# Feed-forward blocks: RMS scale of the up product deferred to the residual update after the down projection

A Trainium2 kernel in raw Bass, reviewed for correctness before it was run.

## The reference

~~~python
import jax, jax.numpy as jnp
from jax import lax
import numpy as np
D_MODEL = 1024
BATCH = 1
SEQ = 512
DEPTH = 2
DEC_BATCH = 8
DEC_SEQ = 1
PAST_LEN = 2048
PAGE_SIZE = 128
N_MIXERS = 2
N_HEADS = 8
QK_NOPE_DIM = 128
QK_ROPE_DIM = 64
QK_HEAD_DIM = QK_NOPE_DIM + QK_ROPE_DIM
V_HEAD_DIM = 128
Q_LORA_RANK = D_MODEL // 2
KV_LORA_RANK = D_MODEL // 4
ROPE_THETA = 10000.0
CONV_WIDTH = 3
D_FF = 2816
EPS = 1e-6
Q_BLOCK = 128
ATTN_SCALE = QK_HEAD_DIM ** -0.5
kernel_name = "hybrid_mla_shortconv_macaron_step"
def rmsnorm(x, g):
    xf = x.astype(jnp.float32)
    inv = lax.rsqrt(jnp.mean(xf * xf, axis=-1, keepdims=True) + EPS)
    return (xf * inv).astype(x.dtype) * g
def rope(x, pos):
    half = QK_ROPE_DIM // 2
    inv_freq = ROPE_THETA ** (-jnp.arange(half, dtype=jnp.float32) / half)
    ang = pos.astype(jnp.float32)[:, None] * inv_freq[None, :]
    shape = (ang.shape[0],) + (1,) * (x.ndim - 3) + (half,)
    cos = jnp.cos(ang).reshape(shape)
    sin = jnp.sin(ang).reshape(shape)
    x1 = x[..., :half].astype(jnp.float32)
    x2 = x[..., half:].astype(jnp.float32)
    return jnp.concatenate([x1 * cos - x2 * sin, x1 * sin + x2 * cos], axis=-1).astype(x.dtype)
def swiglu(h, wg, wu, wd):
    return (jax.nn.silu(h @ wg) * (h @ wu)) @ wd
def mla_project(h, pos, w_dq, q_a_norm, w_uq, w_dkv, kv_a_norm, q_norm):
    cq = rmsnorm(h @ w_dq, q_a_norm)
    q = jnp.einsum('btr,rhd->bthd', cq, w_uq)
    q = jnp.concatenate([q[..., :QK_NOPE_DIM], rope(q[..., QK_NOPE_DIM:], pos)], axis=-1)
    q = rmsnorm(q, q_norm)
    kv = h @ w_dkv
    lat = rmsnorm(kv[..., :KV_LORA_RANK], kv_a_norm)
    kr = rope(kv[..., KV_LORA_RANK:], pos)
    return q, lat, kr
def mla_keys(lat, kr, w_uk, k_norm):
    k_nope = jnp.einsum('...c,chd->...hd', lat, w_uk)
    k_rope = jnp.broadcast_to(kr[..., None, :], k_nope.shape[:-1] + (QK_ROPE_DIM,))
    return rmsnorm(jnp.concatenate([k_nope, k_rope], axis=-1), k_norm)
def mla_prompt(h, w_dq, q_a_norm, w_uq, w_dkv, kv_a_norm, q_norm, k_norm, w_uk, w_uv, w_o):
    b, s, _ = h.shape
    pos = jnp.arange(s, dtype=jnp.int32)
    q, lat, kr = mla_project(h, pos, w_dq, q_a_norm, w_uq, w_dkv, kv_a_norm, q_norm)
    k = mla_keys(lat, kr, w_uk, k_norm)
    v = jnp.einsum('bsc,chd->bshd', lat, w_uv)
    nb = s // Q_BLOCK
    kpos = jnp.arange(s, dtype=jnp.int32)
    def attend_block(args):
        qb, blk = args
        sc = jnp.einsum('bqhd,bkhd->bhqk', qb, k).astype(jnp.float32) * ATTN_SCALE
        qpos = blk * Q_BLOCK + jnp.arange(Q_BLOCK, dtype=jnp.int32)
        sc = jnp.where(kpos[None, :] <= qpos[:, None], sc, -jnp.inf)
        p = jax.nn.softmax(sc, axis=-1).astype(v.dtype)
        return jnp.einsum('bhqk,bkhd->bqhd', p, v)
    qblocks = q.reshape(b, nb, Q_BLOCK, N_HEADS, QK_HEAD_DIM).transpose(1, 0, 2, 3, 4)
    o = lax.map(attend_block, (qblocks, jnp.arange(nb, dtype=jnp.int32)))
    o = o.transpose(1, 0, 2, 3, 4).reshape(b, s, N_HEADS, V_HEAD_DIM)
    return jnp.einsum('bshv,hvd->bsd', o, w_o), lat, kr
def mla_sample(h, cache_latent, cache_krope, page_table,
               w_dq, q_a_norm, w_uq, w_dkv, kv_a_norm, q_norm, k_norm, w_uk, w_uv, w_o):
    ds = h.shape[1]
    pos = PAST_LEN + jnp.arange(ds, dtype=jnp.int32)
    q, lat_new, kr_new = mla_project(h, pos, w_dq, q_a_norm, w_uq, w_dkv, kv_a_norm, q_norm)
    kpos = jnp.arange(PAST_LEN + ds, dtype=jnp.int32)
    qpos = PAST_LEN + jnp.arange(ds, dtype=jnp.int32)
    mask = kpos[None, :] <= qpos[:, None]
    def one_seq(args):
        qs, pages, ln, kn = args
        lat_all = jnp.concatenate([cache_latent[pages].reshape(PAST_LEN, KV_LORA_RANK), ln], axis=0)
        kr_all = jnp.concatenate([cache_krope[pages].reshape(PAST_LEN, QK_ROPE_DIM), kn], axis=0)
        k = mla_keys(lat_all, kr_all, w_uk, k_norm)
        sc = jnp.einsum('qhd,khd->hqk', qs, k).astype(jnp.float32) * ATTN_SCALE
        sc = jnp.where(mask[None], sc, -jnp.inf)
        p = jax.nn.softmax(sc, axis=-1).astype(lat_all.dtype)
        o_lat = jnp.einsum('hqk,kc->qhc', p, lat_all)
        return jnp.einsum('qhc,chd->qhd', o_lat, w_uv)
    o = lax.map(one_seq, (q, page_table, lat_new, kr_new))
    return jnp.einsum('bshv,hvd->bsd', o, w_o), lat_new, kr_new
def short_conv(h, buf, w_conv_in, conv_w, w_conv_out):
    t = h.shape[1]
    bcx = h @ w_conv_in
    gb = bcx[..., :D_MODEL]
    gc = bcx[..., D_MODEL:2 * D_MODEL]
    xv = bcx[..., 2 * D_MODEL:]
    u = gc * xv
    u_ext = jnp.concatenate([buf, u], axis=1)
    y = sum(conv_w[j] * u_ext[:, j:j + t] for j in range(CONV_WIDTH))
    return (gb * y) @ w_conv_out, u_ext[:, -(CONV_WIDTH - 1):]
def setup_inputs(seed: int = 0) -> dict:
    key = jax.random.key(seed)
    ks = iter(jax.random.split(key, 40))
    f32 = jnp.float32
    def w(shape, fan_in):
        return jax.random.normal(next(ks), shape, f32) * (fan_in ** -0.5)
    def gain(shape):
        return 1.0 + 0.05 * jax.random.normal(next(ks), shape, f32)
    n_pages = PAST_LEN // PAGE_SIZE
    n_used = DEC_BATCH * n_pages
    n_pool = (n_used * 5) // 4
    x_prompt = jax.random.normal(next(ks), (BATCH, SEQ, D_MODEL), f32)
    x_sample = jax.random.normal(next(ks), (DEC_BATCH, DEC_SEQ, D_MODEL), f32)
    cache_latent = jax.random.normal(next(ks), (n_pool, PAGE_SIZE, KV_LORA_RANK), f32)
    cache_krope = jax.random.normal(next(ks), (n_pool, PAGE_SIZE, QK_ROPE_DIM), f32)
    state_conv = jax.random.normal(next(ks), (DEC_BATCH, CONV_WIDTH - 1, D_MODEL), f32)
    page_table = jax.random.permutation(next(ks), n_pool)[:n_used].reshape(DEC_BATCH, n_pages).astype(jnp.int32)
    return {
        "x_prompt": x_prompt, "x_sample": x_sample,
        "cache_latent": cache_latent, "cache_krope": cache_krope, "state_conv": state_conv,
        "page_table": page_table,
        "norm_ffn1": gain((DEPTH, D_MODEL)),
        "w_ffn1_gate": w((DEPTH, D_MODEL, D_FF), D_MODEL),
        "w_ffn1_up": w((DEPTH, D_MODEL, D_FF), D_MODEL),
        "w_ffn1_down": w((DEPTH, D_FF, D_MODEL), D_FF),
        "norm_mix": gain((DEPTH, D_MODEL)),
        "norm_ffn2": gain((DEPTH, D_MODEL)),
        "w_ffn2_gate": w((DEPTH, D_MODEL, D_FF), D_MODEL),
        "w_ffn2_up": w((DEPTH, D_MODEL, D_FF), D_MODEL),
        "w_ffn2_down": w((DEPTH, D_FF, D_MODEL), D_FF),
        "w_dq": w((D_MODEL, Q_LORA_RANK), D_MODEL),
        "q_a_norm": gain((Q_LORA_RANK,)),
        "w_uq": w((Q_LORA_RANK, N_HEADS, QK_HEAD_DIM), Q_LORA_RANK),
        "w_dkv": w((D_MODEL, KV_LORA_RANK + QK_ROPE_DIM), D_MODEL),
        "kv_a_norm": gain((KV_LORA_RANK,)),
        "q_norm": gain((QK_HEAD_DIM,)),
        "k_norm": gain((QK_HEAD_DIM,)),
        "w_uk": w((KV_LORA_RANK, N_HEADS, QK_NOPE_DIM), KV_LORA_RANK),
        "w_uv": w((KV_LORA_RANK, N_HEADS, V_HEAD_DIM), KV_LORA_RANK),
        "w_o_attn": w((N_HEADS, V_HEAD_DIM, D_MODEL), N_HEADS * V_HEAD_DIM),
        "w_conv_in": w((D_MODEL, 3 * D_MODEL), D_MODEL),
        "conv_w": w((CONV_WIDTH, D_MODEL), CONV_WIDTH),
        "w_conv_out": w((D_MODEL, D_MODEL), D_MODEL),
    }
def reference(x_prompt, x_sample, cache_latent, cache_krope, state_conv, page_table,
              norm_ffn1, w_ffn1_gate, w_ffn1_up, w_ffn1_down, norm_mix, norm_ffn2,
              w_ffn2_gate, w_ffn2_up, w_ffn2_down,
              w_dq, q_a_norm, w_uq, w_dkv, kv_a_norm, q_norm, k_norm, w_uk, w_uv, w_o_attn,
              w_conv_in, conv_w, w_conv_out):
    xp, xs = x_prompt, x_sample
    mla_w = (w_dq, q_a_norm, w_uq, w_dkv, kv_a_norm, q_norm, k_norm, w_uk, w_uv, w_o_attn)
    for i in range(DEPTH):
        xp = xp + 0.5 * swiglu(rmsnorm(xp, norm_ffn1[i]), w_ffn1_gate[i], w_ffn1_up[i], w_ffn1_down[i])
        xs = xs + 0.5 * swiglu(rmsnorm(xs, norm_ffn1[i]), w_ffn1_gate[i], w_ffn1_up[i], w_ffn1_down[i])
        hp = rmsnorm(xp, norm_mix[i])
        hs = rmsnorm(xs, norm_mix[i])
        if i % N_MIXERS == 0:
            mp, lat_p, kr_p = mla_prompt(hp, *mla_w)
            ms, lat_s, kr_s = mla_sample(hs, cache_latent, cache_krope, page_table, *mla_w)
        else:
            zero_buf = jnp.zeros((hp.shape[0], CONV_WIDTH - 1, D_MODEL), hp.dtype)
            mp, conv_p = short_conv(hp, zero_buf, w_conv_in, conv_w, w_conv_out)
            ms, conv_s = short_conv(hs, state_conv, w_conv_in, conv_w, w_conv_out)
        xp = xp + mp
        xs = xs + ms
        xp = xp + 0.5 * swiglu(rmsnorm(xp, norm_ffn2[i]), w_ffn2_gate[i], w_ffn2_up[i], w_ffn2_down[i])
        xs = xs + 0.5 * swiglu(rmsnorm(xs, norm_ffn2[i]), w_ffn2_gate[i], w_ffn2_up[i], w_ffn2_down[i])
    return (xp, xs, lat_p, kr_p, conv_p, lat_s, kr_s, conv_s)
_drawn_inputs = setup_inputs
def setup_inputs(seed=0):
    import zlib
    import numpy as np
    out = dict(_drawn_inputs(seed))
    spreads = {}
    factors = {'q_a_norm': 5.504, 'q_norm': 5.68, 'k_norm': 5.401}
    for name, (base, spread) in spreads.items():
        noise = np.random.default_rng([zlib.crc32(name.encode()), seed]).standard_normal(out[name].shape)
        drawn = base * np.exp(spread * noise) if base else spread * noise
        out[name] = __import__('jax').numpy.asarray(drawn.astype(out[name].dtype))
    for name, factor in factors.items():
        out[name] = (out[name] * factor).astype(out[name].dtype)
    return out
~~~

## The kernel before

This version passed the check below.

Parts that the change does not touch are left out, as marked.

~~~python
from contextlib import ExitStack
import numpy as np
import concourse.bass as bass
from concourse import mybir
F32 = mybir.dt.float32
F32R = mybir.dt.float32r
I32 = mybir.dt.int32
ALU = mybir.AluOpType
ACT = mybir.ActivationFunctionType
AX = mybir.AxisListType
P = 128
D = 1024
KD = D // P
SEQ = 512
QT = SEQ // P
DEC = 8
T = SEQ + DEC
HALF = T // 2
FF = 2816
NF = FF // P
H = 8
NOPE = 128
ROPE = 64
RH = ROPE // 2
HD = NOPE + ROPE
VD = 128
QR = 512
KQ = QR // P
CL = 256
KC = CL // P
PAST = 2048
PAGE = 128
PAGES = PAST // PAGE
POOL = 160
EPS = 1e-6
ATTN_SCALE = HD ** -0.5
THETA = 10000.0
NEG = -1e30
CONV = 3
RAW = 4
UC = 1024
CHUNK = NF // 2
DOWN = (4, CHUNK - 4)
PAIRS = CHUNK // 2
STEPS = 12
ADDS = 7
KH = KD // 2
W = UC // 2
NT = QT + 1
ROW = CL + 2 + ROPE
ONE = CL
KR = CL + 2
QUAD = 32
GROUPS = P // QUAD
XHALF = D // 2
XG, XS = 0, 72
# ... lines 57 to 78 left out
def build(nc, a, out, stages=("ffn0", "mla", "ffn1", "ffn2", "conv", "ffn3")):
    ctx = ExitStack()
    with ctx:
        def sb(name, shape, dt=F32, scope=ctx):
            return scope.enter_context(nc.sbuf_tensor(name, shape, dt))
        def sem(name):
            return ctx.enter_context(nc.semaphore(name))
        ps = ctx.enter_context(nc.psum_tensor("ps", [P, 8, 512], F32))
# ... lines 87 to 110 left out
        with ExitStack() as z:
# ... lines 112 to 115 left out
            z.enter_context(nc.sbuf_tensor("sqb_space", [P, 8 * T], F32))
            k_nat = sb("k_nat", [P, QT, H * NOPE], F32, z)
        ctx.enter_context(nc.sbuf_tensor("h_space", [P, 2 * KD * T], F32))
# ... lines 119 to 148 left out
        with ExitStack() as m:
# ... lines 150 to 156 left out
            m.enter_context(nc.sbuf_tensor("q_space", [P, 3 * H // 2 * T], F32))
# ... lines 158 to 198 left out
            m.enter_context(nc.sbuf_tensor("k_space", [P, (3 * H // 2 + 8) * SEQ], F32))
# ... lines 200 to 214 left out
            m.enter_context(nc.sbuf_tensor("late_space", [P, 6 * T * 2 + KC * H * NOPE], F32))
# ... lines 216 to 229 left out
            rs = sb("rs", [P, QT * H], F32, m)
            kr_newT = sb("kr_newT", [ROPE, DEC], F32, m)
            gainq = sb("gainq", [P, KQ + 4], F32, m)
            gqc = sb("gqc", [P, 2], F32, m)
        weights_in = [sem(f"weights_in{i}") for i in range(RAW)]
        unit_hi_made, unit_lo_made, unit_used = sem("unit_hi_made"), sem("unit_lo_made"), sem("unit_used")
        part_hi_made, part_lo_made, part_used = sem("part_hi_made"), sem("part_lo_made"), sem("part_used")
        sums_made, kept, added = sem("sums_made"), sem("kept"), sem("added")
        x_part = sem("x_part")
        mix_dve, mix_act, mix_ready = sem("mix_dve"), sem("mix_act"), sem("mix_ready")
        x_in, small_in, consts_made = [sem("x_in0"), sem("x_in1")], sem("small_in"), sem("consts_made")
        xt_made, gains_made, small_T, xs_made = sem("xt_made"), sem("gains_made"), sem("small_T"), sem("xs_made")
        GAINS_T, STATE_T, TAIL_T = 1, 2, 3
        more_in, h_dec_made = sem("more_in"), sem("h_dec_made")
        XS_COPIED, XS_ROUNDED = 1, 2
        x_ready, hh_made, sq_made = sem("x_ready"), sem("hh_made"), sem("sq_made")
        h_ready, acc_done, acc_cleared = sem("h_ready"), sem("acc_done"), sem("acc_cleared")
        stats_made, ms_made, recip_made, inv_made = sem("stats_made"), sem("ms_made"), sem("recip_made"), sem("inv_made")
        gate_scaled, silu_made, up_scaled = sem("gate_scaled"), sem("silu_made"), sem("up_scaled")
        hid_made, hid_hi_made, hid_done = sem("hid_made"), sem("hid_hi_made"), sem("hid_done")
        y_turned, y_copied, y_out = sem("y_turned"), [sem("y_copied_dve"), sem("y_copied_act")], [sem("y_out0"), sem("y_out1")]
        dve_step, pool_step = sem("dve_step"), sem("pool_step")
        stores, rows_out = sem("stores"), sem("rows_out")
        rows_in, wu_in, kv_nat_made = (
            sem("rows_in"), sem("wu_in"), sem("kv_nat_made"))
        WUK_IN, WUV_IN = 16, 32
        SUMS_COPIED, KR_NEW_COPIED = 1, 2
        latn_made, tv_made, tv_hi_made, tv_lo_made = (
            sem("latn_made"), sem("tv_made"), sem("tv_hi_made"), sem("tv_lo_made"))
        kr_made, job_read, turned, k_post_made = (
            sem("kr_made"), sem("job_read"), sem("turned"), sem("k_post_made"))
        row_rec, row_root, ksum_made = (
            sem("row_rec"), sem("row_root"), sem("ksum_made"))
        wuk_turned, wukT_made, qa_heads = (
            sem("wuk_turned"), sem("wukT_made"), sem("qa_heads"))
        qa_hi_made, qa_made, s_new_raw, s_new_read = (
            sem("qa_hi_made"), sem("qa_made"), sem("s_new_raw"), sem("s_new_read"))
# ... lines 267 to 297 left out
        CONSTS_MADE, STATE_COPIED = 1, 2
# ... lines 299 to 304 left out
        ALL = ("ffn0", "mla", "ffn1", "ffn2", "conv", "ffn3")
        GAIN = [ALL.index(s) for s in stages]
        FFN_NORM = [stages.index(f"ffn{i}") if f"ffn{i}" in stages else None for i in range(4)]
        MLA_NORM, CONV_NORM = (stages.index(s) if s in stages else None for s in ("mla", "conv"))
        ROW_USE = {}
        CQ, KV, UQ, UK, UV, WO = 0, 4, 8, 14, 16, 18
        plan, u = [], 0
        PLAIN = 2 + len(DOWN) * KD
        NU = {"ffn": 2 * PLAIN, "mla": 26, "conv": 4 * KD}
# ... lines 314 to 318 left out
        LAST_UNIT = u
        MIXED = {n: (0, 1, 2) if n and stages[n - 1][:3] == "ffn" else ()
# ... lines 321 to 324 left out
        Unit.in_parts = tuple(u0 + UQ + j for s, u0 in plan if s == "mla" for j in range(6))
        def slot(s):
            return ps[:, 2 * s:2 * s + 2, 0:HALF]
        def two(ap):
            return ap.rearrange("p (b n) -> p b n", b=2)
        def load_unit(sp, un, src, n, shape):
            if not (isinstance(un.n, int) and un.n < RAW):
                sp.wait_ge(unit_lo_made, un.n - RAW + 1)
            dst = raw[:, un.slot, 0:n].rearrange("p (k c) -> p k c", k=shape)
            sp.dma_start(dst, src).then_inc(weights_in[un.slot], 16)
        def split_hi(act, un, n=UC, dst=None):
            act.wait_ge(weights_in[un.slot], 16 * (un.turn + 1 + un.more))
            if not (isinstance(un.n, int) and un.n < 2):
                act.wait_ge(unit_used, un.n - 1)
            src = raw[:, un.slot, 0:n]
            if dst is not None:
                src = src.rearrange("p (k c) -> p k c", k=KC)
            nc.scalar.copy(w_hi[:, un.half, 0:n] if dst is None else dst, src).then_inc(unit_hi_made, 1)
        def split_lo(dve, un, n=UC, dst=None):
            dve.wait_ge(unit_hi_made, un.n + 1)
            src = raw[:, un.slot, 0:n]
# ... lines 346 to 361 left out
        def w_unit(un, k, n=P):
            return w_hi[:, un.half, k * n:(k + 1) * n], w_lo[:, un.half, k * n:(k + 1) * n]
        def publish_act(act, n, k, middle=None):
            act.wait_ge(gains_made, 1)
            act.wait_ge(x_ready, KD * n + k + 1)
            nc.scalar.activation(cols(own_h(n)[0], k * T, T), cols(xT, k * T, T), ACT.Copy,
                                 scale=cols(gain, KD * GAIN[n] + k, 1)).then_inc(hh_made, 1)
# ... lines 369 to 373 left out
            nc.scalar.activation(sq[:], cols(xT, k * T, T), ACT.Square).then_inc(sq_made, 1)
        def publish_dve(dve, n, k, middle=None):
            dve.wait_ge(hh_made, KD * n + k + 1)
            nc.vector.scalar_tensor_tensor(out=cols(own_h(n)[1], k * T, T), in0=cols(xT, k * T, T),
# ... lines 378 to 386 left out
        def norm_pe(pe, n):
            if n == 0:
                pe.wait_ge(consts_made, 1)
                pe.wait_ge(x_ready, KD)
                turn_more_rows(pe)
            pe.wait_ge(acc_done, KD * (n + 1))
# ... lines 393 to 396 left out
        def norm_dve(dve, n):
# ... lines 398 to 401 left out
            nc.vector.memset(acc[:], 0.0).then_inc(acc_cleared, 1)
            nc.vector.tensor_scalar(two(inv[:]), slot(3), 1.0 / D, EPS, ALU.mult, ALU.add).then_inc(ms_made, 1)
            if n == 0:
                more_gains(dve)
            dve.wait_ge(ms_made, r + 1)
            nc.vector.reciprocal(sq[:], inv[:]).then_inc(recip_made, 1)
        def norm_act(act, n):
            r = ROW_USE[n]
            act.wait_ge(recip_made, r + 1)
            nc.scalar.activation(inv[:], sq[:], ACT.Sqrt).then_inc(inv_made, 1)
        flat = lambda x: x[:].rearrange("p d k t -> p (d k t)")
        apart = lambda x: x[:].rearrange("p (d k t) -> p d k t", d=4, k=KH)
# ... lines 414 to 419 left out
        PLAIN_UP = 6
        LONG = {CU: 1, M12: 2}
        SHORT = {CG0: (0, 0), CG1: (0, 1), M5: (3, 0), M4: (3, 1), M6: (3, 1), M3: (2, 1), M7: (2, 0)}
        SLOT_FREE = {M12: CG1, M5: CU, M4: CU + 1, M6: M12, M3: M12 + 1, M7: M5}
        SLOT_FREE_IN_PAIR_AHEAD = {CG0: M6, CG1: M3, CU: M7 + 1}
        RAW_FREE = (CG1, CU + 1, M7 + 1, M3)
# ... lines 426 to 428 left out
        class Pair:
            def __init__(self, ch, it):
                self.first = isinstance(it, int) and it == 0
                self.plain = self.first and ch % 2 == 0
# ... lines 433 to 442 left out
            def loaded(self, eng, j):
                un = Unit(self.uc + 2 + j)
                eng.wait_ge(weights_in[un.slot], 16 * (un.turn + un.more - PAIRS + 1 + self.it))
            def raw_half(self, j, h):
                return halves[:, 2 * self.raw_slot(j) + h, :]
# ... lines 448 to 531 left out
        def mixes_dve(dve, n, ks, step):
            at = FFN_AT[int(stages[n][-1])]
            dve.wait_ge(gains_made, 1 + (n > 0))
            for k in ks:
                dve.wait_ge(x_ready, KD * n + (KD if n == 0 else k + KH + 1))
                mix_diff(dve, at, k)
                mix_sums(dve, n, at, k, step)
# ... lines 539 to 591 left out
        def ffn_pe(pe, i, u0, c):
            n, at = FFN_NORM[i], FFN_AT[i]
            ch = 2 * at + c
            uc, t0 = chunk_u0[ch], CHUNK * ch
            (hh, hl), (mh, ml) = own_h(n), own_mix(n)
            for j in range(2):
                un = Unit(uc + j)
                pe.wait_ge(unit_lo_made, un.n + 1)
                if c:
                    pe.wait_ge(x_part, KD * (at + 1) + 7 + j)
                elif j == 0 and n:
                    pe.wait_ge(x_ready, KD * n + SLOT0_FREE[n])
                elif j == 1 and n == 0:
                    pe.wait_ge(x_ready, 4)
                for k in range(KD):
                    if j == 0 and c == 0:
# ... lines 608 to 616 left out
            def plain_tile(pr):
                for j in range(2):
# ... lines 619 to 629 left out
                    if c == 0 and n == 0:
                        pe.wait_ge(x_ready, KD)
                    for h in range(2):
                        q = (CG0, CG1, CU, CU + 1)[2 * j + h]
# ... lines 634 to 641 left out
            if c == 0:
                pr = Pair(ch, 0)
                plain_tile(pr)
                pe.wait_ge(part_lo_made, pr.step(M12 + 1))
# ... lines 646 to 651 left out
            with pe.Fori(1 - c, PAIRS) as it:
                pr = Pair(ch, it)
                plain_tile(pr)
                pe.wait_ge(part_lo_made, pr.step(M12 + 1))
                pe.wait_ge(hid_done, pr.t)
                pe.wait_ge(gate_scaled, pr.t + 1)
                half_product(4, M12, tokens(hh, 0, 0), tokens(hl, 0, 0)).then_inc(part_used, 1)
                half_product(5, M12 + 1, tokens(hh, KH, 0), tokens(hl, KH, 0)).then_inc(part_used, 1)
                pe.wait_ge(part_lo_made, pr.step(M5))
                pe.wait_ge(mix_ready, KH * (at + 1))
                half_product(0, M5, mix(mh, 0), mix(ml, 0)).then_inc(part_used, 1)
                pe.wait_ge(part_lo_made, pr.step(M4))
                half_product(1, M4, mix(mh, 3), mix(ml, 3)).then_inc(part_used, 1)
                pe.wait_ge(part_lo_made, pr.step(M6))
                half_product(2, M6, mix(mh, 1), mix(ml, 1)).then_inc(part_used, 1)
                pe.wait_ge(part_lo_made, pr.step(M3))
                half_product(3, M3, tokens(hh, KH, 1), tokens(hl, KH, 1)).then_inc(part_used, 1)
                pe.wait_ge(part_lo_made, pr.step(M7 + 1))
                pe.wait_ge(up_scaled, pr.t + 1)
                half_product(6, M7, mix(mh, 2), mix(ml, 2)).then_inc(part_used, 2)
            with pe.Fori(0, 2) as it:
                for j in range(8):
                    m, p = j // 2, j % 2
                    un = Unit(uc + 2 + j, it, 8)
                    pe.wait_ge(unit_lo_made, un.n + 1)
                    if m == 0 and p == 0:
                        pe.wait_ge(hid_done, t0 + CHUNK - 1)
                        pe.wait_ge(added, ADDS * (Pair(ch, PAIRS - 1).b + 1) + 1)
                    if p == 0:
                        if c:
                            pe.wait_ge(x_ready, KD * (n + 1) + 4 * it + m - 3)
                        else:
                            pe.wait_ge(x_part, KD * (at + 1) + 4 * it + m - 3)
                    k0 = sum(DOWN[:p])
                    for k in range(DOWN[p]):
                        if m == 0 and k0 + k == CHUNK - 1:
                            pe.wait_ge(hid_done, t0 + CHUNK)
                        mm = product((m + 2) % 4, *w_unit(un, k), g_hi, g_lo, k0 + k, k0 + k == 0, k0 + k == CHUNK - 1)
                    mm.then_inc(unit_used, 1)
        def ffn_act(act, i, u0, c):
            n, at = FFN_NORM[i], FFN_AT[i]
            ch = 2 * at + c
            uc, t0 = chunk_u0[ch], CHUNK * ch
            def gate_silu(t):
                act.wait_ge(gate_scaled, t + 1)
                nc.scalar.activation(silu_t[:], gate_t[:], ACT.Silu).then_inc(silu_made, 1)
            def round_hid(t, f):
                act.wait_ge(hid_made, t + 1)
                nc.scalar.copy(cols(g_hi, f * T, T), hid_t[:]).then_inc(hid_hi_made, 1)
            nxt = Pair(ch, 0)
            if c == 0 and n - 1 == CONV_NORM:
                tails_act(act)
# ... lines 704 to 707 left out
            if c == 0:
                norm_act(act, n)
            gate_silu(t0)
            if n or c:
                part_hi(act, nxt, CU)
            if c == 0:
                mixes_act(act, n, () if 0 in MIXED[n] else (0,))
            def plain_pair():
                pr, nxt = Pair(ch, 0), Pair(ch, 1)
                late = [k for k in range(KH) if k not in MIXED[n]]
                round_hid(pr.t - 1, pr.f - 1)
# ... lines 719 to 729 left out
            def pair(it, last):
                pr = Pair(ch, it)
                round_hid(pr.t - 1, pr.f - 1)
                part_hi(act, pr, M12)
# ... lines 734 to 737 left out
                act.wait_ge(part_used, pr.step(M12))
                nc.scalar.copy(up_t[:, 0:HALF], ps[:, 4, 0:HALF]).then_inc(kept, 1)
                part_hi(act, pr, M6)
                part_hi(act, pr, M3)
# ... lines 742 to 749 left out
                else:
                    nxt = Pair(ch, it + 1)
                    part_hi(act, nxt, CG0)
                    part_hi(act, nxt, CG1)
# ... lines 754 to 762 left out
                    un = Unit(uc + 2 + j + 2, it, 8)
                    if not (isinstance(un.n, int) and un.n >= LAST_UNIT):
                        ahead = DOWN[j % 2] * P
                        split_hi(act, un, ahead if j < 6 or isinstance(it, int) and it == 0 else UC)
                    if j % 2 and c and n + 1 < len(stages):
                        k = 4 * it + j // 2
                        if k - KH in MIXED.get(n + 1, ()):
                            publish_mix_act(act, n + 1, k)
                        else:
                            publish_act(act, n + 1, k)
            down(0)
            down(1)
        def ffn_dve(dve, i, u0, c, step):
            n, at = FFN_NORM[i], FFN_AT[i]
            ch = 2 * at + c
            uc, t0 = chunk_u0[ch], CHUNK * ch
            def scale_gate(s):
                nc.vector.tensor_tensor(two(gate_t[:]), slot(s), two(inv[:]), ALU.mult).then_inc(gate_scaled, 1)
            def scale_up(s):
                nc.vector.tensor_tensor(two(up_t[:]), slot(s), two(inv[:]), ALU.mult).then_inc(up_scaled, 1)
            def hid(t):
                dve.wait_ge(silu_made, t + 1)
                dve.wait_ge(up_scaled, t + 1)
                if not (isinstance(t, int) and t == 0):
                    dve.wait_ge(hid_done, t)
                nc.vector.tensor_tensor(hid_t[:], up_t[:], silu_t[:], ALU.mult).then_inc(hid_made, 1)
            def hid_rest(t, f):
                dve.wait_ge(hid_hi_made, t + 1)
                nc.vector.tensor_tensor(cols(g_lo, f * T, T), hid_t[:], cols(g_hi, f * T, T),
                                        ALU.subtract).then_inc(hid_done, 1)
            nxt = Pair(ch, 0)
            if c == 0 and n - 1 == CONV_NORM:
                tails_dve(dve)
            part_lo(dve, nxt, CG0)
            part_lo(dve, nxt, CG1)
            if c == 0:
                norm_dve(dve, n)
            if n == 0 and c == 0:
                part_lo(dve, nxt, CU)
            dve.wait_ge(inv_made, ROW_USE[n] + 1)
            dve.wait_ge(unit_used, uc + 1)
            scale_gate(0)
            if n or c:
                part_lo(dve, nxt, CU)
            dve.wait_ge(unit_used, uc + 2)
            scale_up(1)
            hid(t0)
            if c == 0:
                mixes_dve(dve, n, () if 0 in MIXED[n] else (0,), step)
            def plain_pair():
                pr, nxt = Pair(ch, 0), Pair(ch, 1)
                late = [k for k in range(KH) if k not in MIXED[n]]
                hid_rest(pr.t - 1, pr.f - 1)
                dve.wait_ge(part_used, pr.step(CG1))
                scale_gate(2)
                part_lo(dve, pr, M12)
                dve.wait_ge(part_used, pr.step(CU + 1))
                scale_up(3)
                hid(pr.t)
                plain_up_lo(dve, pr)
                hid_rest(pr.t, pr.f)
                mixes_dve(dve, n, late[-3:-2], step)
                part_lo(dve, nxt, CG0)
                part_lo(dve, nxt, CG1)
                dve.wait_ge(part_used, pr.step(M3))
                scale_gate(0)
                mixes_dve(dve, n, late[-2:-1], step)
                dve.wait_ge(part_used, pr.step(STEPS - 1))
                part_lo(dve, nxt, CU)
                scale_up(1)
                hid(pr.t + 1)
                mixes_dve(dve, n, late[-1:], step)
            def pair(it, last):
                pr = Pair(ch, it)
                hid_rest(pr.t - 1, pr.f - 1)
                dve.wait_ge(part_used, pr.step(CG1))
                scale_gate(2)
                part_lo(dve, pr, M12)
                first_sums(dve, pr)
                part_lo(dve, pr, M5)
                dve.wait_ge(part_used, pr.step(CU + 1))
                scale_up(3)
                hid(pr.t)
                part_lo(dve, pr, M4)
                more_sums(dve, pr)
                part_lo(dve, pr, M6)
                part_lo(dve, pr, M3)
                hid_rest(pr.t, pr.f)
                dve.wait_ge(part_used, pr.step(M12 + 1))
                dve.wait_ge(kept, pr.b + 1)
                first, second = slice(0, HALF), slice(HALF, T)
                m = lambda b: ps[:, b, 0:HALF]
                add = ADDS * (pr.b + 1)
                nc.vector.tensor_tensor(gate_t[:, first], m(5), up_t[:, first], ALU.add).then_inc(added, 1)
                part_lo(dve, pr, M7)
                dve.wait_ge(part_used, pr.step(M6))
                dve.wait_ge(added, add + 1)
                nc.vector.tensor_tensor(up_t[:, first], m(2), up_t[:, first], ALU.add).then_inc(added, 1)
                dve.wait_ge(added, add + 2)
                nc.vector.tensor_tensor(gate_t[:, second], m(0), up_t[:, first], ALU.add).then_inc(added, 1)
                if last:
                    split_lo(dve, Unit(uc + 2), DOWN[0] * P)
                else:
                    nxt = Pair(ch, it + 1)
                    part_lo(dve, nxt, CG0)
                dve.wait_ge(part_used, pr.step(M3))
                dve.wait_ge(added, add + 3)
                nc.vector.tensor_tensor(gate_t[:, second], m(3), gate_t[:, second], ALU.add).then_inc(added, 1)
                dve.wait_ge(added, add + 4)
                nc.vector.tensor_tensor(gate_t[:], gate_t[:], inv[:], ALU.mult).then_inc(gate_scaled, 1)
                if not last:
                    part_lo(dve, nxt, CG1)
                dve.wait_ge(part_used, pr.step(M7 + 1))
                nc.vector.tensor_tensor(up_t[:, second], m(6), up_t[:, first], ALU.subtract).then_inc(added, 1)
                dve.wait_ge(added, add + 5)
                nc.vector.tensor_tensor(up_t[:, first], m(1), up_t[:, second], ALU.add).then_inc(added, 1)
                if last:
                    split_lo(dve, Unit(uc + 3), DOWN[1] * P)
                dve.wait_ge(added, add + 6)
                nc.vector.tensor_tensor(up_t[:, second], up_t[:, second], m(0), ALU.subtract).then_inc(added, 1)
                dve.wait_ge(added, add + 7)
                nc.vector.tensor_tensor(up_t[:], up_t[:], inv[:], ALU.mult).then_inc(up_scaled, 1)
                hid(pr.t + 1)
                if last:
                    hid_rest(pr.t + 1, pr.f + 1)
                else:
                    part_lo(dve, nxt, CU)
            if c == 0:
                plain_pair()
            with dve.Fori(1 - c, PAIRS - 1) as it:
                pair(it, False)
            pair(PAIRS - 1, True)
            def down(it):
                for j in range(8):
                    un = Unit(uc + 2 + j + 2, it, 8)
                    if not (isinstance(un.n, int) and un.n >= LAST_UNIT):
                        ahead = DOWN[j % 2] * P
                        split_lo(dve, un, ahead if j < 6 or isinstance(it, int) and it == 0 else UC)
                    if j % 2:
                        m = j // 2
                        k = 4 * it + m
                        dve.wait_ge(unit_used, Unit(uc + 2 + j, it, 8).n + 1)
                        xk = two(cols(xT, k * T, T))
                        nc.vector.scalar_tensor_tensor(out=xk, in0=slot((m + 2) % 4), scalar=0.5, in1=xk,
                                                       op0=ALU.mult, op1=ALU.add).then_inc(x_ready if c else x_part, 1)
                        if c and n + 1 < len(stages):
                            if k - KH in MIXED.get(n + 1, ()):
                                publish_mix_dve(dve, n + 1, k, step)
                            else:
                                publish_dve(dve, n + 1, k)
            down(0)
            down(1)
        def add_sp(sp, u0, w, it):
            w = w.rearrange("(k p) d -> p k d", p=P)
            for j in range(4):
                load_unit(sp, Unit(u0 + j, it, 4), w[:, :, bass.ds((4 * it + j) * P, P)], UC, KD)
        def add_pe(pe, u0, n, mh, ml, operand=None):
            with pe.Fori(0, 2) as it:
                for j in range(4):
                    un = Unit(u0 + j, it, 4)
                    pe.wait_ge(unit_lo_made, un.n + 1)
                    pe.wait_ge(x_ready, KD * n + 4 * it + j - 3)
                    for k in range(KD):
                        if operand is not None and j == 0 and k in (0, KD - 1):
                            pe.wait_ge(operand, KD - 1 if k == 0 else KD)
                        mm = product(j, *w_unit(un, k), mh, ml, k, k == 0, k == KD - 1)
# ... lines 929 to 934 left out
        def add_dve(dve, u0, n):
            with dve.Fori(0, 2) as it:
                for j in range(4):
                    split_lo(dve, Unit(u0 + j + 2, it, 4))
                    dve.wait_ge(unit_used, Unit(u0 + j, it, 4).n + 1)
                    xk = two(cols(xT, (4 * it + j) * T, T))
                    nc.vector.tensor_tensor(xk, slot(j), xk, ALU.add).then_inc(x_ready, 1)
                    publish_dve(dve, n, 4 * it + j)
        conv_u = a["w_conv_in"].rearrange("(k p) d -> p k d", p=P)
# ... lines 944 to 952 left out
        def conv_pe(pe, u0):
            n = CONV_NORM
            pe.wait_ge(x_ready, KD * n + SLOT0_FREE[n])
            for j in range(3 * KD):
                un = Unit(u0 + j)
# ... lines 958 to 977 left out
        def conv_out_pe(pe, u0, n):
# ... lines 979 to 993 left out
            for j in range(2, KD):
                pe.wait_ge(unit_lo_made, u0 + j + 1)
                if j >= 4:
                    pe.wait_ge(x_ready, KD * n + j - 3)
                part(j, range(KD)).then_inc(unit_used, 1)
        def tails_pe(pe):
# ... lines 1000 to 1026 left out
        def conv_dve(dve, u0, step):
# ... lines 1028 to 1037 left out
            for j in range(3 * KD):
# ... lines 1039 to 1053 left out
                step.link(nc.vector.tensor_tensor(two(cb[:]), xv, two(ca[:]), ALU.mult))
                nc.vector.tensor_tensor(two(cg[:]), gb, two(inv[:]), ALU.mult).then_inc(conv_read, 1)
                if m >= 2:
                    dve.wait_ge(tail_made, 2 * (m - 1))
                step.link(nc.vector.tensor_tensor(us[:, 0:DEC], cb[:, 0:DEC], inv[:, 0:DEC], ALU.mult))
                nc.vector.tensor_tensor(us[:, DEC + 2:], cb[:, DEC:], inv[:, DEC:], ALU.mult).then_inc(u_made, 1)
                if j == 3 * KD - 1:
                    split_lo(dve, Unit(u0 + j + 2))
# ... lines 1062 to 1080 left out
        QSLOT = (3, 0, 1)
        KB = (6, 7, 0, 1, 2, 3)
        XB, ZB = 4, 5
        J_V = 2 * NT
        J_KT = J_V + 2 * QT
        J_END = J_KT + 3 * QT
        Z_QS, Z_FOLD, Z_QA, Z_KR, Z_NEW = P, P + H * DEC, 2 * P, 3 * P, 3 * P + 2 * DEC
# ... lines 1088 to 1111 left out
        def mla_sp(sp, u0):
# ... lines 1113 to 1123 left out
            for j in range(2):
                load_unit(sp, Unit(u0 + KV + j), dkv[:, 2 * j:2 * j + 2, :], 2 * (CL + ROPE), 2)
            sp.wait_ge(x_ready, KD * (n + 1))
            sp.wait_ge(gainq_made, 1)
            sp.dma_start(kv_row[:], a["kv_a_norm"].partition_broadcast(P)).then_inc(rows_in, 16)
# ... lines 1129 to 1133 left out
            for j in range(6):
# ... lines 1135 to 1137 left out
                for k in range(KQ):
                    dst = raw[:, un.slot, k * 2 * P:(k + 1) * 2 * P].rearrange("p (h c) -> p h c", h=4 if j < 2 else 2)
                    sp.dma_start(dst, src[:, k]).then_inc(weights_in[un.slot], 16)
            for g in range(2):
                load_unit(sp, Unit(u0 + UK + g), wuk_src[:, :, g * 512:(g + 1) * 512], UC, KC)
# ... lines 1143 to 1149 left out
            sp.dma_start(out["krope_sample"].rearrange("b o c -> (b o) c"), kr[0:DEC, QT, :]).then_inc(rows_out, 16)
            def sequence(b, s, used=None):
                cache = (cache0, cache1)[s]
                for p in range(PAGES):
# ... lines 1154 to 1184 left out
        def mla_pe(pe, u0):
            n = MLA_NORM
            pe.wait_ge(x_ready, KD * n + SLOT0_FREE[n])
            for m in range(KQ):
                un = Unit(u0 + CQ + m)
# ... lines 1190 to 1485 left out
        SPAN = ((0, 384), (384, 384), (768, 264))
# ... lines 1487 to 1647 left out
        def decode_dve(dve, step):
# ... lines 1649 to 1671 left out
            def softmax_part(s, cnt, t, g, o=0):
# ... lines 1673 to 1697 left out
                if t == 8:
                    dve.wait_ge(pv_made, cnt)
                    nc.vector.tensor_copy(ol[:], ps[:, o, 0:CL + 1]).then_inc(ol_made, 1)
                    dve.wait_ge(ol_made, cnt)
                    nc.vector.tensor_scalar(own_den[:], same_head[:], ol[:, CL:CL + 1], None, ALU.mult).then_inc(own_den_made, 1)
                if t == 11:
                    dve.wait_ge(ol_turned, cnt)
# ... lines 1705 to 1744 left out
        def mla_act(act, u0):
# ... lines 1746 to 1751 left out
            for m in range(KQ):
# ... lines 1753 to 1760 left out
                if m >= 2:
                    act.wait_ge(accy_made, m - 1)
                nc.scalar.activation(two(accy[:]) if m == 0 else two(sq[:]), slot(m), ACT.Square).then_inc(sqy_made, 1)
                if m == 0:
                    root(0, st[:, rx, :], st[:, rx - 1, :])
# ... lines 1766 to 1778 left out
            for t in range(12):
# ... lines 1780 to 1785 left out
                if t < 4:
                    if t >= 2:
                        act.wait_ge(swapped, t - 1)
                    nc.scalar.copy(two(qrw[:, t % 2, :]), src).then_inc(raw_copied, 1)
                if t >= 8:
                    act.wait_ge(stats1_made, 1)
                nc.scalar.activation(two(sqb[:, t % 8, :]), src, ACT.Square).then_inc(sqq_made, 1)
                if t == 0:
                    root(1, st[:, rlat, :], st[:, rlat - 1, :])
# ... lines 1795 to 1816 left out
            act.wait_ge(q_stats_made, 1)
            nc.scalar.copy(two(accy[:]), ps[:, XB:XB + 2, 0:HALF]).then_inc(stat_copied, 1)
            for i in range(NT):
                keys(1, i)
# ... lines 1821 to 1867 left out
        def mla_dve(dve, u0, step):
            n = MLA_NORM
            link = step.link
            def lo(u, m_=UC, dst=None):
                split_lo(dve, Unit(u0 + u), m_, dst)
            nkv = 2 * (CL + ROPE)
# ... lines 1874 to 1919 left out
            def q_leave(e):
                dve.wait_ge(sqq_made, e + 1)
                src = slot(QSLOT[e % 3])
                if e < 4:
                    nc.vector.tensor_tensor(two(q_r[:, e, :]), src, two(cosT[:]), ALU.mult).then_inc(q_left, 1)
                else:
                    nc.vector.tensor_scalar(two(q_n[:, e - 4, :]), src, gqc[:, 0:1], None, ALU.mult).then_inc(q_left, 1)
            def q_turn(p):
                dve.wait_ge(swapped, p + 1)
                if p:
                    dve.wait_ge(qr_made, p)
                nc.vector.tensor_tensor(two(rope_t[:]), ps[:, XB:XB + 2, 0:HALF], two(sinT[:]), ALU.mult).then_inc(swap_read, 1)
                dve.wait_ge(swap_read, p + 1)
                dve.wait_ge(q_left, p + 1)
# ... lines 1934 to 2072 left out
        def turn_x(pe, k):
            if k % 4 == 0:
                pe.wait_ge(x_in[k // 4], 16 * QT)
            if k >= 6:
                pe.wait_ge(x_ready, k - 5)
            for t in range(QT):
                mm = nc.tensor.transpose(ps[:, 2 + k % 6, t * P:(t + 1) * P], x_nat[:, t, k * P:(k + 1) * P], ident[:])
# ... lines 2080 to 2083 left out
        def start_act(act):
# ... lines 2085 to 2104 left out
            def copy_x(k):
                act.wait_ge(h_ready, k + 1)
                nc.scalar.copy(xT[:, k * T + DEC:(k + 1) * T], ps[:, 2 + k % 6, :]).then_inc(x_ready, 1)
            round_x(0)
            split_hi(act, Unit(0))
# ... lines 2110 to 2119 left out
            for q in range(4):
                act.wait_ge(x_ready, KD)
                nc.scalar.activation(square_t[q][:], xT[:, (2 + q) * T:(3 + q) * T], ACT.Square).then_inc(sq_made, 1)
        def start_dve(dve, step):
            nc.vector.memset(acc[:], 0.0).then_inc(acc_cleared, 1)
            nc.vector.memset(hid_t[:, 0:1], 0.0).then_inc(added, ADDS)
            xd = xT[:].rearrange("p (k t) -> p k t", k=KD)[:, :, 0:DEC]
            dve.wait_ge(gains_made, 1)
# ... lines 2128 to 2130 left out
            nc.vector.tensor_tensor(h_lo[:].rearrange("p (k t) -> p k t", k=KD)[:, :, 0:DEC], h_dec[:],
                                    h_hi[:].rearrange("p (k t) -> p k t", k=KD)[:, :, 0:DEC], ALU.subtract).then_inc(x_part, KD)
            for k in range(KD):
                dve.wait_ge(hh_made, k + 1)
# ... lines 2135 to 2140 left out
            for k, ready in ((0, 1), (1, 2), (6, 3), (7, 4)):
                dve.wait_ge(x_ready, ready)
                c = slice(k * T, (k + 1) * T)
                if n:
                    dve.wait_ge(acc_done, n)
                step.link(nc.vector.tensor_tensor(gate_t[:], xT[:, c], xT[:, c], ALU.mult))
                dve.wait_ge(acc_cleared, 1)
                nc.vector.tensor_tensor(acc[:], acc[:], gate_t[:], ALU.add).then_inc(acc_done, 1)
                n += 1
            for q in range(4):
# ... lines 2151 to 2156 left out
        STORES = 3 * ("conv" in stages)
        def final_x():
            return KD * (1 + len(stages))
        def end_pe(pe):
            pe.wait_ge(x_ready, final_x())
            for t in range(NT):
                c0, w = col0(t), width(t)
# ... lines 2164 to 2189 left out
        FFN_AT = {int(s[-1]): k for k, s in enumerate([s for s in stages if s[:3] == "ffn"])}
# ... lines 2191 to 2245 left out
_INS = ["x_prompt", "x_sample", "cache_latent", "cache_krope", "state_conv", "page_table",
# ... lines 2247 to 2249 left out
_OUTS = [("y_prompt", (1, SEQ, D)), ("y_sample", (DEC, 1, D)),
# ... lines 2251 to 2260 left out
def prepare(nc, inputs, stages=None):
# ... lines 2262 to 2265 left out
    for name, value in given.items():
        value = np.ascontiguousarray(value)
        arrays[f"in_{name}"] = value
        a[name] = nc.dram_tensor(f"in_{name}", value.shape, mybir.dt.from_np(value.dtype), kind="ExternalInput").ap()
    for name, shape in _OUTS:
        out[name] = nc.dram_tensor(f"out_{name}", shape, F32, kind="ExternalOutput").ap()
# ... lines 2272 to 2284 left out
~~~

## The change

The inverse RMS is one factor per token, and tokens are the columns of every product. It can therefore be taken out of the up branch and applied once after the down projection. The hidden product now multiplies the raw up result (in PSUM for plain tiles, in `up_t` for combined tiles) directly by the SiLU output, which removes one VectorE pass per hidden tile. The residual update becomes two VectorE instructions: 0.5 times the down result times `inv` into `gate_t`, then an add into `xT`. `down_scaled` replaces `up_scaled`, and the PE waits on `hid_made` before it writes over the up slot.

~~~diff
--- before.py
+++ after.py
@@ -244,9 +244,9 @@
         XS_COPIED, XS_ROUNDED = 1, 2
         x_ready, hh_made, sq_made = sem("x_ready"), sem("hh_made"), sem("sq_made")
         h_ready, acc_done, acc_cleared = sem("h_ready"), sem("acc_done"), sem("acc_cleared")
         stats_made, ms_made, recip_made, inv_made = sem("stats_made"), sem("ms_made"), sem("recip_made"), sem("inv_made")
-        gate_scaled, silu_made, up_scaled = sem("gate_scaled"), sem("silu_made"), sem("up_scaled")
+        gate_scaled, silu_made, down_scaled = sem("gate_scaled"), sem("silu_made"), sem("down_scaled")
         hid_made, hid_hi_made, hid_done = sem("hid_made"), sem("hid_hi_made"), sem("hid_done")
         y_turned, y_copied, y_out = sem("y_turned"), [sem("y_copied_dve"), sem("y_copied_act")], [sem("y_out0"), sem("y_out1")]
         dve_step, pool_step = sem("dve_step"), sem("pool_step")
         stores, rows_out = sem("stores"), sem("rows_out")
@@ -666,9 +666,9 @@
                 half_product(2, M6, mix(mh, 1), mix(ml, 1)).then_inc(part_used, 1)
                 pe.wait_ge(part_lo_made, pr.step(M3))
                 half_product(3, M3, tokens(hh, KH, 1), tokens(hl, KH, 1)).then_inc(part_used, 1)
                 pe.wait_ge(part_lo_made, pr.step(M7 + 1))
-                pe.wait_ge(up_scaled, pr.t + 1)
+                pe.wait_ge(hid_made, pr.t + 1)
                 half_product(6, M7, mix(mh, 2), mix(ml, 2)).then_inc(part_used, 2)
             with pe.Fori(0, 2) as it:
                 for j in range(8):
                     m, p = j // 2, j % 2
@@ -777,16 +777,16 @@
             ch = 2 * at + c
             uc, t0 = chunk_u0[ch], CHUNK * ch
             def scale_gate(s):
                 nc.vector.tensor_tensor(two(gate_t[:]), slot(s), two(inv[:]), ALU.mult).then_inc(gate_scaled, 1)
-            def scale_up(s):
-                nc.vector.tensor_tensor(two(up_t[:]), slot(s), two(inv[:]), ALU.mult).then_inc(up_scaled, 1)
-            def hid(t):
+            def hid(t, s=None):
                 dve.wait_ge(silu_made, t + 1)
-                dve.wait_ge(up_scaled, t + 1)
                 if not (isinstance(t, int) and t == 0):
                     dve.wait_ge(hid_done, t)
-                nc.vector.tensor_tensor(hid_t[:], up_t[:], silu_t[:], ALU.mult).then_inc(hid_made, 1)
+                if s is None:
+                    nc.vector.tensor_tensor(hid_t[:], up_t[:], silu_t[:], ALU.mult).then_inc(hid_made, 1)
+                else:
+                    nc.vector.tensor_tensor(two(hid_t[:]), slot(s), two(silu_t[:]), ALU.mult).then_inc(hid_made, 1)
             def hid_rest(t, f):
                 dve.wait_ge(hid_hi_made, t + 1)
                 nc.vector.tensor_tensor(cols(g_lo, f * T, T), hid_t[:], cols(g_hi, f * T, T),
                                         ALU.subtract).then_inc(hid_done, 1)
@@ -804,10 +804,9 @@
             scale_gate(0)
             if n or c:
                 part_lo(dve, nxt, CU)
             dve.wait_ge(unit_used, uc + 2)
-            scale_up(1)
-            hid(t0)
+            hid(t0, 1)
             if c == 0:
                 mixes_dve(dve, n, () if 0 in MIXED[n] else (0,), step)
             def plain_pair():
                 pr, nxt = Pair(ch, 0), Pair(ch, 1)
@@ -816,10 +815,9 @@
                 dve.wait_ge(part_used, pr.step(CG1))
                 scale_gate(2)
                 part_lo(dve, pr, M12)
                 dve.wait_ge(part_used, pr.step(CU + 1))
-                scale_up(3)
-                hid(pr.t)
+                hid(pr.t, 3)
                 plain_up_lo(dve, pr)
                 hid_rest(pr.t, pr.f)
                 mixes_dve(dve, n, late[-3:-2], step)
                 part_lo(dve, nxt, CG0)
@@ -828,10 +826,9 @@
                 scale_gate(0)
                 mixes_dve(dve, n, late[-2:-1], step)
                 dve.wait_ge(part_used, pr.step(STEPS - 1))
                 part_lo(dve, nxt, CU)
-                scale_up(1)
-                hid(pr.t + 1)
+                hid(pr.t + 1, 1)
                 mixes_dve(dve, n, late[-1:], step)
             def pair(it, last):
                 pr = Pair(ch, it)
                 hid_rest(pr.t - 1, pr.f - 1)
@@ -840,10 +837,9 @@
                 part_lo(dve, pr, M12)
                 first_sums(dve, pr)
                 part_lo(dve, pr, M5)
                 dve.wait_ge(part_used, pr.step(CU + 1))
-                scale_up(3)
-                hid(pr.t)
+                hid(pr.t, 3)
                 part_lo(dve, pr, M4)
                 more_sums(dve, pr)
                 part_lo(dve, pr, M6)
                 part_lo(dve, pr, M3)
@@ -880,9 +876,8 @@
                     split_lo(dve, Unit(uc + 3), DOWN[1] * P)
                 dve.wait_ge(added, add + 6)
                 nc.vector.tensor_tensor(up_t[:, second], up_t[:, second], m(0), ALU.subtract).then_inc(added, 1)
                 dve.wait_ge(added, add + 7)
-                nc.vector.tensor_tensor(up_t[:], up_t[:], inv[:], ALU.mult).then_inc(up_scaled, 1)
                 hid(pr.t + 1)
                 if last:
                     hid_rest(pr.t + 1, pr.f + 1)
                 else:
@@ -902,10 +897,12 @@
                         m = j // 2
                         k = 4 * it + m
                         dve.wait_ge(unit_used, Unit(uc + 2 + j, it, 8).n + 1)
                         xk = two(cols(xT, k * T, T))
-                        nc.vector.scalar_tensor_tensor(out=xk, in0=slot((m + 2) % 4), scalar=0.5, in1=xk,
-                                                       op0=ALU.mult, op1=ALU.add).then_inc(x_ready if c else x_part, 1)
+                        nc.vector.scalar_tensor_tensor(out=two(gate_t[:]), in0=slot((m + 2) % 4), scalar=0.5, in1=two(inv[:]),
+                                                       op0=ALU.mult, op1=ALU.mult).then_inc(down_scaled, 1)
+                        dve.wait_ge(down_scaled, KD * ch + k + 1)
+                        nc.vector.tensor_tensor(xk, two(gate_t[:]), xk, ALU.add).then_inc(x_ready if c else x_part, 1)
                         if c and n + 1 < len(stages):
                             if k - KH in MIXED.get(n + 1, ()):
                                 publish_mix_dve(dve, n + 1, k, step)
                             else:
~~~

## The check

The check is the build for the chip, then a run in the instruction-level simulator with its race detector on. The run must end, and the outputs must be finite and agree with the reference within bounds. The ways it can end:

A. it passes
B. a data race: two accesses to the same memory (SBUF, PSUM or DRAM) that nothing orders, a PSUM bank conflict among them
C. a semaphore race: a wait that different increments can meet, or an increment or clear that is not ordered with a wait and can change what the wait sees
D. deadlock or hang: instructions wait on each other for ever, whether the build finds the cycle, the simulator stops, or the run times out
E. NaN or inf turns up in an output or on the way
F. wrong values: finite, but they differ from the reference by more than the check allows
G. a read of memory that was never written or still holds another tile's data, or an access out of bounds
H. the build refuses the kernel: no space, an operand or instruction that the hardware rules do not allow, or a check of the builder such as low-precision accumulation
I. the chip stops the program with an error

## The review, before the run

**Algebra and lifetime of `inv`.** The down projection contracts over features, so a per-token factor commutes with it. The gate still receives `inv` before SiLU. Within a feed-forward stage `inv` is rewritten only in `norm_dve`/`norm_act`, which run when `c == 0`, so it survives both chunks and their `down` calls. The hi/lo split of `hid_t` is relative, so larger unscaled values cost no precision. Safe.

**PSUM slots 1 and 3.** These are now read by `hid(t, s)` instead of `scale_up`.
- M7 into bank 6 waits `hid_made >= pr.t + 1`. `hid` increments once per tile, exactly as `up_scaled` did.
- Slot 1 is reused only after `hid_done >= pr.t`. In the plain pair it is reused after `part_lo(M12)`, which follows `hid_rest(pr.t - 1)`. Both imply that `hid` has finished.
- No new cycle: `part_lo(M7)` already followed `hid(pr.t)` in the VectorE stream.
- Each `hid` that is given a slot has one PSUM operand, and the `two(...)` shapes match.

**`up_t`.** The ScalarE copy into its first half follows `round_hid(pr.t - 1)`, which waits for the last `hid` that read `up_t`. Safe.

**`down_scaled`.** Eight increments per chunk against `KD * ch + k + 1`, with `ch = 2 * at + c` and `k` from 0 to 7. The counts match, and the read of `gate_t` after its write is ordered.

**Down slots.** The PE waits on `x_part`/`x_ready`, now incremented by the add. The add itself waits for the PSUM reader through `down_scaled`. Safe.

**`gate_t` as scratch, against ScalarE.** The chunk's last `hid` waits `silu_made`, so ScalarE has finished reading `gate_t`. Safe.

**`gate_t` as scratch, against itself: least trusted.** There is one buffer for eight values of `k`. The add for `k` reads `gate_t`, and the `scalar_tensor_tensor` for `k + 1` writes it. Both are on VectorE, and nothing in between waits for the add.

With `c == 1` and a following stage, the publish step closes this. `publish_act` waits `x_ready`, and `publish_dve` waits `hh_made`. With `c == 0` the add increments `x_part` and nothing is published. The last stage's `c == 1` is equally bare.

The indirect routes fail by count. Take the add for `m`, at `j = 2m+1`:
- The next write, at `j = 2m+3`, waits `unit_used >= uc + 2m + 6`, meaning unit `uc + 2m + 5` is done.
- The PE ran that unit after its `unit_lo_made`. That `split_lo` was issued at `j = 2m+1`, before the add.
- The PE's wait for output `m+1` is `x_part >= KD * (at + 1) + 4 * it + m - 2`, which covers only the add for `m - 3`.
- `split_lo` at `j = 2m+3` waits for ScalarE's `split_hi`, whose own wait is `unit_used >= uc + 2m + 6` again.
- The raw-slot reload reaches back to a still older `split_lo`.

The add for `k = 7` has the same exposure to the next chunk's `scale_gate(0)`. The PE's first unit there waits only for `x_part` at 7, which is the add for `k = 6`.

**Does VectorE program order suffice for a write after a read?** The passing code suggests that it does not:
- `dve.wait_ge(added, add + 1)` guards only the read of `up_t[:, first]` by the previous sum, although `part_lo(M7)` stands between the two.
- `add + 6` guards only a read of `up_t[:, second]`.
- `dve.wait_ge(hid_done, t)` in `hid` guards only `hid_rest`'s read of `hid_t`.
- `start_dve` waits `acc_done` before it reuses `gate_t`.

The new scratch lacks this guard. A wait on `x_part`/`x_ready` before each rewrite of `gate_t`, or two alternating buffers, would supply it. The numbers themselves would probably come out right, so the race detector is what would object. The remaining doubt is whether it accepts same-engine write-after-read.

Chances: A 19%, B 72%, C 2%, D 2%, E 0.5%, F 2%, G 0.5%, H 1.5%, I 0.5%.

Forecast: B.

## The result

The version failed with a data race.

~~~text
RaceCondition: Single-core race (core 0)
WRITE(gate_t) without proper synchronization with prior op READ(gate_t) which is DVE instruction #170, but this WRITE is only synchronized with DVE instructions through #169.
Prior Instruction I-19460 : DVE TensorTensor wait:S[down_scaled]>=1 out=[dt.float32@xT_set:[[4160, 128], [1, 520]]] in=[dt.float32@gate_t_set:[[520, 128], [1, 520]], dt.float32@xT_set:[[4160, 128], [1, 520]]] op=AluOpType.add  update:S[x_part]++1
Current Instruction I-19466 : DVE TensorScalarPtr wait:S[unit_used]>=6 out=[dt.float32@gate_t_set:[[520, 128], [1, 520]]] in=[dt.float32@ps_set+3072:[[4096, 128], [512, 2], [1, 260]], 0.5, dt.float32@inv_set:[[520, 128], [1, 520]]] op0=AluOpType.mult reverse0=False op1=AluOpType.mult reverse1=False apply_transpose=False is_tensor_scalar_addr=False is_scalar_tensor_tensor=True is_tensor_tensor_scan=False negate_second_output=False  update:S[down_scaled]++1
~~~

## The repair

A later version passed the same check. Against the failing version:

~~~diff
--- before.py
+++ after.py
@@ -892,22 +892,23 @@
                     un = Unit(uc + 2 + j + 2, it, 8)
                     if not (isinstance(un.n, int) and un.n >= LAST_UNIT):
                         ahead = DOWN[j % 2] * P
                         split_lo(dve, un, ahead if j < 6 or isinstance(it, int) and it == 0 else UC)
                     if j % 2:
                         m = j // 2
                         k = 4 * it + m
                         dve.wait_ge(unit_used, Unit(uc + 2 + j, it, 8).n + 1)
                         xk = two(cols(xT, k * T, T))
-                        nc.vector.scalar_tensor_tensor(out=two(gate_t[:]), in0=slot((m + 2) % 4), scalar=0.5, in1=two(inv[:]),
+                        dve.wait_ge(x_ready if c else x_part, KD * (n + 1 if c else at + 1) + k)
+                        nc.vector.scalar_tensor_tensor(out=two(up_t[:]), in0=slot((m + 2) % 4), scalar=0.5, in1=two(inv[:]),
                                                        op0=ALU.mult, op1=ALU.mult).then_inc(down_scaled, 1)
                         dve.wait_ge(down_scaled, KD * ch + k + 1)
-                        nc.vector.tensor_tensor(xk, two(gate_t[:]), xk, ALU.add).then_inc(x_ready if c else x_part, 1)
+                        nc.vector.tensor_tensor(xk, two(up_t[:]), xk, ALU.add).then_inc(x_ready if c else x_part, 1)
                         if c and n + 1 < len(stages):
                             if k - KH in MIXED.get(n + 1, ()):
                                 publish_mix_dve(dve, n + 1, k, step)
                             else:
                                 publish_dve(dve, n + 1, k)
             down(0)
             down(1)
         def add_sp(sp, u0, w, it):
             w = w.rearrange("(k p) d -> p k d", p=P)
~~~

## Why

**The fault.** The change makes `gate_t` the scratch for all eight outputs `k` of a chunk. For each `k`, VectorE writes it with `nc.vector.scalar_tensor_tensor(out=two(gate_t[:]), ...)` and reads it with `nc.vector.tensor_tensor(xk, two(gate_t[:]), xk, ALU.add)`. The line between them, `dve.wait_ge(down_scaled, KD * ch + k + 1)`, orders the read after the write. Where nothing is published after the add, as with `c == 0`, nothing orders the next write after that read.

**Placing the message.** The prior instruction waits `S[down_scaled]>=1`. `KD * ch + k + 1 = 1` gives `ch = 0`, `k = 0`, which is the first add of the first chunk. It increments `x_part`, as `c == 0` does. The current instruction reads `ps_set+3072`. With 512 elements per bank that is bank 6, hence slot 3, and `(m + 2) % 4 = 3` gives `m = 1`. Its wait `unit_used>=6` fits `Unit(uc + 2 + j, it, 8).n + 1` at `j = 3` with `uc = 0`. So the pair is the add for `k = 0` and the rewrite for `k = 1`, the first place where the scratch is used again.

**Why the detector saw coverage only through #169.**
- Instruction #170 is the add itself. The `down_scaled` wait in front of it covers the `scalar_tensor_tensor` before it, which fits #169.
- `unit_used>=6` means the PE has run unit 5. The PE waited for that unit's `unit_lo_made`, which `split_lo` raises at `j = 1`, before the add in the same trip.
- The PE's wait on `x_part` for that output, made at `j = 2`, is at `KD * (at + 1) + 4 * it + m - 3`. That is 8 + 1 - 3 = 6, while `start_dve` has already raised `x_part` by `KD` = 8, so it says nothing about the add.

The detector does not accept program order on VectorE as ordering one compute instruction's write after another's read.

**The repair.** The line that removes the reported race is `dve.wait_ge(x_ready if c else x_part, KD * (n + 1 if c else at + 1) + k)`, placed before the write. For `c == 0`, `at == 0` the count stands at 8 before the first add, so at `k = 1` the wait asks for 9, which is the increment of the add for `k = 0`. For `c == 1` the same count runs on `x_ready`, from the base `KD * (n + 1)`. From `k = 1` on it waits for the previous add, which stands earlier in the same stream, so it adds no cycle there; at `k = 0` it asks only for the base count. It orders the real accesses and does not merely silence the check.

Moving the scratch from `gate_t` to `up_t` does not bear on the reported pair. It does address a second exposure, the add for `k = 7` at the end of a `c == 0` chunk. That add was followed by the next chunk's `scale_gate(0)`, which writes `gate_t`. Of `x_part`, the PE's first unit there asks only for `KD * (at + 1) + 7`, the add for `k = 6`. The first `hid` of that chunk waits `unit_used` at `uc + 2`. The PE's second unit, which raises that count, waits for `KD * (at + 1) + 8`. By the lines shown, the first write of `up_t` in the new chunk is the ScalarE copy after `round_hid`, which waits for that `hid`, so it comes after every add.

The removal of `up_scaled`, the wait on `hid_made` and the PSUM operands of `hid` stay as they were. They have no part in the fault.

**Not settled.** No run shows the new wait with `gate_t` kept, so it is open whether the move was needed. Lines left out between the chunks might also close that second exposure. No run shows whether the failing version's values were right.

## On a chip

Nothing shown settles this; harm looks unlikely for the reported pair. The Trainium skill's page "VectorE: DVE Perf Modes" says that the next operation waits for the pipe to empty, though one that is not held starts earlier, and that stale data measured between two consecutive operations (a read after a write) vanished with one operation in between. It gives no measurement of a write after a read, and here the `split_lo` calls for `j = 2` and `j = 3` stand between the add and the rewrite.

## The review in hindsight

The review was right, and it named the pair that the tool reported: "The add for `k` reads `gate_t`, and the `scalar_tensor_tensor` for `k + 1` writes it."

Two steps decided it. The first was to follow the indirect routes by count. Its `unit_used >= uc + 2m + 6` is the `unit_used>=6` of the message for `m = 0`, and its remark that the matching `split_lo` was issued "before the add" explains why that wait does not help.

The second was to ask whether same-engine order suffices and to answer from the passing code. The wait `added, add + 1` guards only a read by the previous sum, and `hid_done` in `hid` guards only a read of `hid_t`.

Its first proposed remedy, a wait on `x_part`/`x_ready` before each rewrite, is the one the repair uses. The hand-over from `k = 7` to `scale_gate(0)`, which it also named, is the place that the move to `up_t` takes care of.

## What to carry to other kernels

When one instruction is split into two with a scratch buffer between them inside a loop, two orders are needed: the read after the write, and the next trip's write after that read. This race detector asks for the second even when both are compute instructions on VectorE. Follow each wait before the rewrite back to the exact increment it covers, because a wait on another engine's progress may reach only as far as an instruction just before the read. Count the hand-over to the next user of the scratch as well as the trips of the loop.
